# A change to a kernel

A Trainium2 kernel in Tile. Each change is traced through the code before it is run; then its result is given, and at the end why.

## The inputs

From the reference program:

~~~python
D_MODEL = 1024
BATCH = 1
SEQ = 128
DEPTH = 2
DEC_BATCH = 1
DEC_SEQ = 1024
PAST_LEN = 256
GRID_W = 64
N_MIXERS = 2
N_DIFF_LAYERS = (DEPTH + 1) // 2
N_SWA_LAYERS = DEPTH // 2
DIFF_HEADS = 8
DIFF_HD = 64
SWA_HEADS = 16
SWA_KV_HEADS = 4
SWA_GROUP = SWA_HEADS // SWA_KV_HEADS
SWA_HD = 64
ROT_DIM = 64
WINDOW = 128
BLOCK = 128
D_FF = -(-8 * D_MODEL // (3 * 256)) * 256
D_QKV_DIFF = 3 * DIFF_HEADS * 2 * DIFF_HD
D_QKV_SWA = (SWA_HEADS + 2 * SWA_KV_HEADS) * SWA_HD
ROPE_BASE = 10000.0
EPS = 1e-6
NEG_INF = -1e30
kernel_name = "hybrid_diff_swa_dit_step"
_drawn_inputs = setup_inputs
def setup_inputs(seed: int = 0) -> dict:
    key = jax.random.key(seed)
    ks = jax.random.split(key, 24)
    f32 = jnp.float32
    n = lambda k, s: jax.random.normal(k, s, f32)
    D = D_MODEL
    return {
        "x_prompt": n(ks[0], (BATCH, SEQ, D)),
        "x_sample": n(ks[1], (DEC_BATCH, DEC_SEQ, D)),
        "cache_diff_k": n(ks[2], (DEC_BATCH, N_DIFF_LAYERS, PAST_LEN, DIFF_HEADS, 2 * DIFF_HD)),
        "cache_diff_v": n(ks[3], (DEC_BATCH, N_DIFF_LAYERS, PAST_LEN, DIFF_HEADS, 2 * DIFF_HD)),
        "cache_swa_k": n(ks[4], (DEC_BATCH, N_SWA_LAYERS, PAST_LEN, SWA_KV_HEADS, SWA_HD)),
        "cache_swa_v": n(ks[5], (DEC_BATCH, N_SWA_LAYERS, PAST_LEN, SWA_KV_HEADS, SWA_HD)),
        "c": n(ks[6], (DEC_BATCH, D)),
        "c_ctx": n(ks[7], (D,)),
        "w_mod": n(ks[8], (DEPTH, D, 6 * D)) * (0.5 * D ** -0.5),
        "b_mod": n(ks[9], (DEPTH, 6 * D)) * 0.01,
        "norm_g": 1.0 + 0.05 * n(ks[10], (DEPTH, 4, D)),
        "w_qkv_diff": n(ks[11], (N_DIFF_LAYERS, D, D_QKV_DIFF)) * D ** -0.5,
        "diff_lambda": n(ks[12], (N_DIFF_LAYERS, 4, DIFF_HD)) * 0.1,
        "diff_subln_g": 1.0 + 0.05 * n(ks[13], (N_DIFF_LAYERS, 2 * DIFF_HD)),
        "w_o_diff": n(ks[14], (N_DIFF_LAYERS, DIFF_HEADS * 2 * DIFF_HD, D)) * (DIFF_HEADS * 2 * DIFF_HD) ** -0.5,
        "w_qkv_swa": n(ks[15], (N_SWA_LAYERS, D, D_QKV_SWA)) * D ** -0.5,
        "swa_sink": n(ks[16], (N_SWA_LAYERS, SWA_HEADS)) * 0.5,
        "w_o_swa": n(ks[17], (N_SWA_LAYERS, SWA_HEADS * SWA_HD, D)) * (SWA_HEADS * SWA_HD) ** -0.5,
        "w_gate": n(ks[18], (DEPTH, D, D_FF)) * D ** -0.5,
        "w_up": n(ks[19], (DEPTH, D, D_FF)) * D ** -0.5,
        "w_down": n(ks[20], (DEPTH, D_FF, D)) * D_FF ** -0.5,
    }
def setup_inputs(seed=0):
    import zlib
    import numpy as np
    out = dict(_drawn_inputs(seed))
    spreads = {}
    factors = {'diff_lambda': 2.93, 'diff_subln_g': 11.656, 'swa_sink': 8.0, 'cache_diff_k': 2.797}
    for name, (base, spread) in spreads.items():
        noise = np.random.default_rng([zlib.crc32(name.encode()), seed]).standard_normal(out[name].shape)
        drawn = base * np.exp(spread * noise) if base else spread * noise
        out[name] = __import__('jax').numpy.asarray(drawn.astype(out[name].dtype))
    for name, factor in factors.items():
        out[name] = (out[name] * factor).astype(out[name].dtype)
    return out
~~~

## The kernel

This version passes the check below. Parts that the changes do not touch are left out, as marked.

~~~python
import math
from contextlib import ExitStack
import concourse.bass as bass
import concourse.tile as tile
from concourse import mybir
from concourse.masks import make_identity
from concourse._compat import with_exitstack
F32 = mybir.dt.float32
F32R = mybir.dt.float32r
BF16 = mybir.dt.bfloat16
AF = mybir.ActivationFunctionType
ALU = mybir.AluOpType
# ... lines 13 to 15 left out
P = 128
D = 1024
KB = D // P
SEQ = 128
LAT = 1024
NTB = 9
TB_PROMPT = 8
PAST = 256
NCB = PAST // P
DFF = 2816
NDF = DFF // P
HD = 64
# ... lines 28 to 30 left out
SG = 4
# ... lines 32 to 38 left out
def hybrid_step(ctx: ExitStack, tc: tile.TileContext, x_prompt, x_sample, cache_diff_k, cache_diff_v,
# ... lines 40 to 54 left out
    const = ctx.enter_context(tc.tile_pool(name="const", bufs=1))
# ... lines 56 to 58 left out
    act.copy(out=ident_r, in_=ident)
    sel_f = const.tile([P, 2, 2], F32, name="sel_f")
    dve.memset(sel_f, 0.0)
    for cd in range(2):
        dve.memset(sel_f[:, cd, cd:cd + 1], 1.0)
    sel = const.tile([P, 2, 2], F32R, name="sel")
    act.copy(out=sel, in_=sel_f)
# ... lines 66 to 77 left out
            ps.tile([P, 512], F32, name="room", tag=tag, bufs=n)
        return ps
    def wsplit(raw, hi, lo, scale=None, eng=dve):
# ... lines 81 to 95 left out
    def sumsq(parts, junk):
        ss = small8("ss")
        c0 = 0
        for i, x in enumerate(parts):
            n = x.shape[-1]
            act.activation(out=junk[:, c0:c0 + n], in_=x, func=AF.Square, accum_out=ss[:, i:i + 1])
            c0 += n
        if len(parts) == 2:
            dve.tensor_tensor(out=ss[:, 0:1], in0=ss[:, 0:1], in1=ss[:, 1:2], op=ALU.add)
        return ss
# ... lines 106 to 111 left out
        return small.tile([P, 8], F32, name=name, tag="s1", bufs=8)
    def pre_norm(rs, xt, G, sh, xn, eng=pool):
        dve.scalar_tensor_tensor(out=xn, in0=xt, scalar=rs, in1=G, op0=ALU.mult, op1=ALU.mult)
        eng.tensor_tensor(out=xn, in0=xn, in1=sh, op=ALU.add)
    def post_norm(yv, rs, gg, xt, xo, t, eng=pool):
        n = xt.shape[-1] // len(yv)
        for i, y in enumerate(yv):
            cs = slice(i * n, (i + 1) * n)
            dve.scalar_tensor_tensor(out=t[:, cs], in0=y, scalar=rs, in1=gg[:, cs], op0=ALU.mult, op1=ALU.mult)
        eng.tensor_tensor(out=xo, in0=t, in1=xt, op=ALU.add)
    def turn_hT(ps, pos, xn, hT):
        for half in range(2):
# ... lines 124 to 134 left out
    class Mod:
        def __init__(self, sb, parts, bufs, tag="bc"):
            self.sb, self.parts, self.bufs, self.tag = sb, parts, bufs, tag
            self.cd = None
        def get(self, tb):
            if self.cd != cond_of(tb):
                self.cd = cond_of(tb)
                self.t = [bcast(self.sb, l, j, self.cd, self.tag, self.bufs) for l, j in self.parts]
            return self.t
    def alloc_hT(rooms):
        return [[new(rooms[2 * pos + f], [P, KB, P], F32R, "h" + "hl"[f]) for pos in range(NTB)] for f in range(2)]
    def rows_in(tiles, l, j, n0, n):
        br = next(tiles)
        dma(out=br, in_=b_mod[l:l + 1, j * D + n0:j * D + n0 + n].broadcast_to([2, n]))
        gi = {1: 0, 2: 1, 4: 2, 5: 3}.get(j)
        if gi is None:
            return br, None
        gr = next(tiles)
        dma(out=gr, in_=norm_g[l, gi:gi + 1, n0:n0 + n].broadcast_to([2, n]))
        return br, gr
    def rows_out(l, j, n0, n, r, br, gr):
        dve.tensor_tensor(out=br, in0=r, in1=br, op=ALU.add)
        if j in (1, 4):
            dve.scalar_tensor_tensor(out=br, in0=br, scalar=1.0, in1=gr, op0=ALU.add, op1=ALU.mult)
        elif gr is not None:
            dve.tensor_tensor(out=br, in0=br, in1=gr, op=ALU.mult)
        dma(out=mod_d[l, j, :, n0:n0 + n], in_=br)
    def row_tiles(sb, tag, bufs):
        while True:
            yield sb.tile([P, 512], F32, name="mrow", tag=tag, bufs=bufs)[0:2, :]
    def mod_task(sb, ps, l, j, ring):
        for half in range(2):
            n0 = j * D + half * 512
            acc = [sb.tile([P, 512], F32, name="macc", tag="macc", bufs=2) for _ in range(2)]
            for k2 in range(KB // 2):
                w = ring.raw([P, 2, 512], F32, "wmod")
                dma(out=w, in_=w_mod[l, k2 * 256:(k2 + 1) * 256, n0:n0 + 512].rearrange("(a p) n -> p a n", p=P))
                for a in range(2):
                    kb = 2 * k2 + a
                    for cd in range(2):
# ... lines 175 to 177 left out
                        else:
                            dve.scalar_tensor_tensor(out=acc[cd], in0=w[:, a, :], scalar=sc[:, kb, cd:cd + 1],
                                                     in1=acc[cd], op0=ALU.mult, op1=ALU.add)
                yield
            hl = []
            los = ring.raw([P, 2, 512], F32R, "mlo")
            for cd in range(2):
                hi, lo = sb.tile([P, 512], F32R, name="mhi", tag="mhl", bufs=2), los[:, cd, :]
                wsplit(acc[cd], hi, lo)
                hl.append((hi, lo))
            pre = rows_in(row_tiles(sb, "mrow", 2), l, j, half * 512, 512)
            yield
            r = ps.tile([2, 512], F32, name="mrow", tag="t", bufs=2)
            for cd in range(2):
                for i in range(2):
# ... lines 193 to 206 stand in the diff
                    a = macc[:, cd * 512:(cd + 1) * 512]
                    if kb == 0:
                        dve.tensor_scalar(out=a, in0=w, scalar1=sc[:, kb, cd:cd + 1], scalar2=None, op0=ALU.mult)
# ... lines 210 to 228 stand in the diff
                next(gen)
            except StopIteration:
                return
    def drain(gen):
        for _ in gen:
            pass
    def chain(*gens):
        for g in gens:
            yield from g
    class Start:
        def __init__(self, ps, sb, ring, hT):
            self.ps, self.sb, self.ring, self.hT = ps, sb, ring, hT
            self.xt, self.tp, self.bc, self.rows, self.rs = {}, {}, {}, {}, {}
        def modulation(self, hooks):
            ps, sb, ring = self.ps, self.sb, self.ring
            crows = sb.tile([16, P], F32, name="crows")
            pieces, raw = [(kb, j) for kb in range(KB) for j in (1, 0)], {}
            def fetch(i):
                for f in hooks.get(i, ((), ()))[0]:
                    f()
                kb, j = pieces[i]
                raw[i] = ring.w([P, D], F32, "wm0")
                dma(out=raw[i], in_=w_mod[0, kb * P:(kb + 1) * P, j * D:(j + 1) * D])
# ... lines 252 to 262 left out
            sch, scl = [sb.tile([P, KB, 2], F32R, name=f"sc{f}") for f in "hl"]
            wsplit(sc, sch, scl)
            rows = [[ps.tile([2, 512], F32, name="mrow0", tag="b", bufs=4) for _ in range(2)] for _ in range(2)]
            for i, (kb, j) in enumerate(pieces):
# ... lines 267 to 270 left out
                for n in range(2):
                    cs = slice(n * 512, (n + n1) * 512)
                    if n * n1 < 2:
                        wsplit(x[:, cs], hi[:, cs], w[:, cs])
                    cs = slice(n * 512, (n + 1) * 512)
# ... lines 276 to 288 left out
        def columns(self, j, rows, bg):
            cols, ps = self.cols, self.ps
            mrow = self.ring.w([P, D], F32, "mrow")[0:2, :]
# ... lines 292 to 332 left out
        def modulate(self, tb):
            cd, ts = cond_of(tb), []
# ... lines 335 to 370 left out
    class Ring:
        def __init__(self, raws, ws):
            self.rooms, self.n = (raws, ws), [0, 0]
        def take(self, i, shape, dt, name):
            rooms = self.rooms[i]
            pool_, tag, bufs = rooms[self.n[i] % len(rooms)]
            self.n[i] += 1
            return pool_.tile(shape, dt, name=name, tag=tag, bufs=bufs)
        def raw(self, shape, dt, name):
            return self.take(0, shape, dt, name)
        def w(self, shape, dt, name):
            return self.take(1, shape, dt, name)
    def new(room, shape=(P, D), dt=F32, name="room"):
        pool_, tag, bufs = room
        return pool_.tile(list(shape), dt, name=name, tag=tag, bufs=bufs)
    class Rooms:
        def __init__(self, rooms, lent=()):
            self.free, self.lent, self.of = list(rooms), set(lent), {}
        def take(self, shape=(P, D), dt=F32, name="room"):
            room = self.free.pop(0)
            t = new(room, shape, dt, name)
            self.of[id(t)] = (t, room)
# ... lines 393 to 401 stand in the diff
        return [(pool_, tag, 1) for tag in tags]
    class Wqkv:
        def __init__(self, l, ring, n, k2):
            self.ring, self.scale = ring, 0.125 if n < 2 else None
            self.x = ring.raw([P, 2, 512], F32, "wraw")
            w_ap = (w_qkv_diff[0] if l == 0 else w_qkv_swa[0])[k2 * 256:(k2 + 1) * 256, n * 512:(n + 1) * 512]
            dma(out=self.x, in_=w_ap.rearrange("(a p) n -> p a n", p=P))
        def split(self, eng=dve):
            self.hl = self.ring.w([P, 2, 512], F32R, "whi"), self.ring.w([P, 2, 512], F32R, "wlo")
            wsplit(self.x, *self.hl, self.scale, eng)
            return self
    class Qkv:
        def __init__(self, l, ps, sb, ring, hT):
            self.l, self.ps, self.sb, self.ring, self.hT = l, ps, sb, ring, hT
# ... lines 416 to 427 left out
        def mm(self, n, tb, k0=0, k1=KB, mid=()):
# ... lines 429 to 442 left out
        def split(self, key, x, g, dst, t0, eng=pool):
            xv = x[:, 0:g * HD].rearrange("p (g d) -> p g d", d=HD)
            st = self.sb.tile([P, 8, 2, HD], F32R, name="st", tag="st", bufs=3 - self.l)
            dve.tensor_copy(out=st[:, 0:g, 0, :], in_=xv)
            eng.tensor_tensor(out=st[:, 0:g, 1, :], in0=xv, in1=st[:, 0:g, 0, :].bitcast(F32), op=ALU.subtract)
            self.st[key] = (st, g, dst, t0)
# ... lines 449 to 526 left out
        def run(self, order, gens, hooks, g0=0):
            seq = [(n, tb) for n in order for tb in self.order]
            for i in range(len(seq) + 2):
# ... lines 530 to 541 left out
                if i < len(seq):
                    k, pos = divmod(i, NTB)
                    if k + 1 < len(order):
                        ws = self.ws.setdefault(order[k + 1], [])
# ... lines 546 to 658 left out
            wo = [[wo_pool.tile([P, D], F32R, name=f"wo{f}{kb}") for f in "hl"] for kb in range(KB)]
# ... lines 660 to 780 left out
    def swa_kv(sb, g, rooms=None):
# ... lines 782 to 786 left out
    def swa_q(sb, g, tbs, rooms=None):
# ... lines 788 to 892 left out
            wo = [[wo_pool.tile([P, D], F32R, name=f"wo{f}{kb}") for f in "hl"] for kb in range(KB)]
# ... lines 894 to 935 left out
    class SwaPrompts:
# ... lines 937 to 946 left out
        def load(self):
            rows = slice((NCB + TB_PROMPT) * P, (NCB + NTB) * P)
# ... lines 949 to 999 left out
        def hooks(self):
# ... lines 1001 to 1005 left out
    class OProj:
# ... lines 1007 to 1010 left out
        def early(self, what, *arg):
# ... lines 1012 to 1018 left out
        def stat(self, tb, half):
# ... lines 1020 to 1023 left out
            r, ss = self.r[tb], self.ss[tb]
# ... lines 1025 to 1031 left out
        def scale(self, tb):
            if self.l == 1:
                return
            r, ss, rs = self.r[tb], self.ss[tb], small8("rs8")
# ... lines 1036 to 1041 left out
        def begin(self, ps, wo, hT, room, bcs):
            self.ps, self.wo, self.hT, self.room, self.bcs = ps, wo, hT, room, bcs
            self.xts = rooms(self.l, self.pre, "Kq"[self.l])
        def mod(self, tb):
            cd = cond_of(tb)
# ... lines 1047 to 1056 left out
        def turn(self, tb):
# ... lines 1058 to 1060 left out
            for half in range(2):
# ... lines 1062 to 1068 left out
                else:
                    act.copy(out=o32[:, ks, :], in_=tp)
                pool_round(oh[:, ks, :], o32[:, ks, :])
                dve.tensor_tensor(out=ol[:, ks, :], in0=o32[:, ks, :], in1=oh[:, ks, :].bitcast(F32), op=ALU.subtract)
        def proj(self, tb, n):
            oh, ol = self.ohl[tb]
            a = self.ps.tile([P, 512], F32, name="oacc", tag="b", bufs=4)
            self.acc.setdefault(tb, []).append(a)
            for kb in range(KB):
                hi, lo = [w[:, n * 512:(n + 1) * 512] for w in self.wo[kb]]
                pe.matmul(a, lhsT=oh[:, kb, :], rhs=hi, start=(kb == 0), stop=False)
                pe.matmul(a, lhsT=oh[:, kb, :], rhs=lo, start=False, stop=False)
                pe.matmul(a, lhsT=ol[:, kb, :], rhs=hi, start=False, stop=(kb == KB - 1))
        def norms(self, tb, part):
# ... lines 1083 to 1094 stand in the diff
            if 0 <= i < NTB and (what, i, *arg) not in self.done:
                getattr(self, what)(OORDER[i], *arg)
        def step(self, i, hooks):
            for k, what, *arg in (
                    (0, "load_x"), (1, "turn"), (3 - self.l, "load"), (-1, "norms", 0), (2, "stat", 0), (2, "stat", 1),
                    (0, "proj", 0), *(((None, 0), (2, "scale")), ((None, 0), (2, "scale")))[self.l],
                    (-1, "norms", 1), (-1, "norms", 2), (0, "proj", 1), (None, 1)):
                if k is None:
                    for f in hooks.get((i, what), ()):
                        f()
                else:
                    self.do(i + k, what, *arg)
# ... lines 1107 to 1109 left out
    class Halves:
# ... lines 1111 to 1113 left out
        def lay(self, part, rooms):
            for name in self.NAMES:
                for f, d in enumerate((self.hi, self.lo)):
                    d[name, part] = new(next(rooms), [P, 4, PARTS[part]], F32R, name + "hl"[f])
        def turned(self, xn):
            tps = []
            for half in range(2):
                tp = self.ps.tile([P, 4, P], F32, name="tp_n", tag="u", bufs=2)
                for j in range(4):
                    kb = half * 4 + j
                    pe.transpose(tp[:, j, :], xn[:, kb * P:(kb + 1) * P], ident)
                tps.append(tp)
            return tps
        def first(self, part, c, a, raw):
            for i, name in enumerate(("B11", "B21")):
                act.copy(out=self.hi[name, part][:, :, c:c + a[i].shape[-1]], in_=a[i])
                dve.tensor_copy(out=raw[:, i], in_=a[i])
        def second(self, part, c, b, raws):
            n = b[0].shape[-1]
            r1, r2, r3 = raws
            B11, B21, T1, T2, B22, T = r1[:, 0], r1[:, 1], r2[:, 0], r2[:, 1], r3[:, 0], r3[:, 1]
# ... lines 1135 to 1160 stand in the diff
                tps = self.turned(x)
                if i == 0:
                    raws.append(new(rooms[0], [P, 2, 4, n], F32, "raw"))
                    self.first(part, c, [tp[:, :, 0:n] for tp in tps], raws[0])
                if i == len(xs) - 1:
                    raws += [new(r, [P, 2, 4, n], F32, "raw") for r in rooms[1:]]
                    self.second(part, c, [tp[:, :, P - n:P] if n < P else tp for tp in tps], raws)
    NORMS = ("00 01 02 10 11 12 20 21 22 30 31 32").split()
# ... lines 1169 to 1191 stand in the diff
                u = w[d, "u"] = rooms.take((P, D), F32R, "fhl")
                act.copy(out=u[:, 0:512], in_=A22)
                dve.tensor_tensor(out=u[:, 512:D], in0=A22, in1=u[:, 0:512].bitcast(F32), op=ALU.subtract)
                rooms.give(w[d, "r", 1])
            else:
                i = {"g": 0, "a": "s0", "b": "s1"}[what[1]]
                raw, t = w[d, "r", i], rooms.take((P, D), F32R, "f" + what[0])
                w[d, what[0], i] = t
                if what[0] == "h":
                    act.copy(out=t, in_=raw)
                else:
                    dve.tensor_tensor(out=t, in0=raw, in1=w[d, "h", i].bitcast(F32), op=ALU.subtract)
                    rooms.give(raw)
        PRODUCTS = (("X", 0, 0, "B11"), ("Z", 0, 1, "B21"), ("X", "s0", 1, "T2"), ("Y", "s1", 0, "T3"),
                    ("X", "s0", 0, "T1"), ("X", "s1", 1, "B22"), ("Y", 1, 1, "T4"))
        DONE = {1: 0, 4: "s0", 5: "s1"}
        PREP = (("s0",), ("s1", "hg"), ("lg", "ha"), ("la", "hb"), ("lb",), ("u",), ())
        def product(self, d, k, part):
            to, i, half, name = self.PRODUCTS[k]
            n = PARTS[part]
            acc = self.acc
            first = k in (0, 1, 3)
            more = {} if first else {"skip_group_check": True}
# ... lines 1215 to 1220 stand in the diff
            else:
                hi, lo = [self.w[d, f, i][:, half * 512:(half + 1) * 512] for f in "hl"]
            hi, lo = [x.rearrange("p (a n) -> p a n", n=P) for x in (hi, lo)]
            xh, xl = self.hv.hi[name, part], self.hv.lo[name, part]
            for kb in range(4):
                pe.matmul(o, lhsT=hi[:, kb, :], rhs=xh[:, kb, :], start=(first and kb == 0), stop=False, **more)
                pe.matmul(o, lhsT=hi[:, kb, :], rhs=xl[:, kb, :], start=False, stop=False, **more)
                pe.matmul(o, lhsT=lo[:, kb, :], rhs=xh[:, kb, :], start=False, stop=(kb == 3),
                          **more)
            self.sums(d, k, part)
        def post(self, name, part):
            t = self.pt.tile([P, 320], F32, name=name, tag=name, bufs=2 if name == "U4" else 3)
            return t[:, 0:PARTS[part]]
        def sums(self, d, k, part):
            acc, t, n = self.acc, self.sums_of.setdefault(part, {}), PARTS[part]
            X, Y, Z = [acc[to, part][:, 0:n] if (to, part) in acc else None for to in "XYZ"]
            if k == 0:
                t["1"] = self.post("s1", part)
                act.copy(out=t["1"], in_=X)
            elif k == 1:
                dve.tensor_tensor(out=t["1"], in0=Z, in1=t["1"], op=ALU.add)
            elif k == 2:
                t["2"] = self.post("U2", part)
                act.copy(out=t["2"], in_=X)
                act.activation(out=t["1"], in_=t["1"], func=AF.Silu)
# ... lines 1246 to 1256 stand in the diff
                pool.tensor_tensor(out=t["1"], in0=t["1"], in1=t["2"], op=ALU.mult)
                self.store(d, t["1"], part, 0)
        def store(self, d, x, part, half):
            for t0, t1, c in A_COLS[part, half]:
                dma(out=a_d[d * P:(d + 1) * P, c:c + t1 - t0], in_=x[:, t0:t1])
        def free(self, d, k):
            if k in self.DONE:
                self.rooms.give(*[self.w[d, f, self.DONE[k]] for f in "hl"])
# ... lines 1265 to 1279 stand in the diff
                        self.free(0, k)
                        self.ahead(1, k)
                elif d < NDF - 1:
                    for k in range(7):
                        for part in range(2):
# ... lines 1285 to 1292 stand in the diff
                        for k in range(7):
                            self.product(d, k, part)
                            if part:
                                self.free(d, k)
                                for f in ahead[k] if k < len(ahead) else ():
                                    f()
        def ahead(self, d, k):
            for what in self.PREP[k]:
                self.prep(d, what)
            if k == 6 and d + 1 < NDF:
                self.fetch(d + 1)
        def load_w(self, g, d):
            rooms, c, n = self.rooms, g * 3 * P, 3 * P
            x, a = rooms.take(name="fraw"), rooms.take(name="araw")
            dma(out=x, in_=w_down[self.l, d * P:(d + 1) * P, :])
            dma(out=a[:, 0:n], in_=a_d[d * P:(d + 1) * P, c:c + n])
            h, lo, ahl = [rooms.take((P, D), F32R, name) for name in ("fh", "fl", "ahl")]
            act.copy(out=h, in_=x)
            dve.tensor_tensor(out=lo, in0=x, in1=h.bitcast(F32), op=ALU.subtract)
            act.copy(out=ahl[:, n:2 * n], in_=a[:, 0:n])
            dve.tensor_tensor(out=ahl[:, 0:n], in0=a[:, 0:n], in1=ahl[:, n:2 * n].bitcast(F32), op=ALU.subtract)
            rooms.give(x, a)
            self.w[g, d] = h, lo, ahl
        def down(self, g, d, j):
            hi, lo, av = self.w[g, d]
            c = (j if g < 2 else (j + 1) % 3) * P
            al, ah = [av[:, f * 384 + c:f * 384 + c + P] for f in range(2)]
            for n in range(2):
                if d == 0:
                    self.acc[j, n] = self.ps.tile([P, 512], F32, name="dacc", tag="bt"[j // 2], bufs=(4, 2)[j // 2])
                cs, acc = slice(n * 512, (n + 1) * 512), self.acc[j, n]
                pe.matmul(acc, lhsT=ah, rhs=hi[:, cs], start=(d == 0), stop=False)
                pe.matmul(acc, lhsT=ah, rhs=lo[:, cs], start=False, stop=False)
                pe.matmul(acc, lhsT=al, rhs=hi[:, cs], start=False, stop=(d == NDF - 1))
        def out(self, g, j):
            tb = GROUPS[g][j]
            y = self.ys[tb] = new(self.yx[j], name="yacc")
            act.copy(out=y[:, 0:512], in_=self.acc[j, 0])
            dve.tensor_copy(out=y[:, 512:D], in_=self.acc[j, 1])
        def downs(self, mods, yx, hT, ahead=()):
# ... lines 1333 to 1347 stand in the diff
                    if 1 <= d <= len(NORMS):
                        part, j = [int(x) for x in NORMS[d - 1]]
                        if part < 2 or self.l == 0:
# ... lines 1351 to 1359 stand in the diff
                if g == 2 and d == 17:
                    self.mod(TB_PROMPT)
            for j in range(3):
                for d in range(NDF - self.nlast, NDF):
                    self.down(2, d, j)
                self.last(j)
        def last(self, j):
# ... lines 1367 to 1369 left out
            else:
# ... lines 1371 to 1374 left out
                for i in range(2):
                    cs = slice(i * 512, (i + 1) * 512)
# ... lines 1377 to 1381 left out
        def mod(self, tb):
            cd = cond_of(tb)
# ... lines 1384 to 1406 left out
    junk = const.tile([P, D], F32, name="junk")
    class Layer:
        def __init__(self, l, pre, s1_all=None):
# ... lines 1410 to 1413 left out
        def begin(self, stack):
            l, op, self.stack, self.low = self.l, self.op, stack, ExitStack()
            self.ps = gemm_psum(stack.enter_context(psum(f"gp{l + 1}")))
            H = self.H = ring_rooms(stack.enter_context(sbuf(f"H{l}", "left")), [f"h{i}" for i in range(18)])
            L = self.L = ring_rooms(self.low.enter_context(sbuf(f"L{l}", "left")), [f"l{i}" for i in range(9 + l)])
            f = self.f = Ffn(l, self.ps)
            pp = (Prompts, SwaPrompts)[l](H, self.ps, self.s1_all)
            hooks = pp.hooks()
            hooks[-1, 1] = [lambda: op.mod(0), pp.load][::1 - 2 * l]
            where = dict(zip(("x0", "x1", "x2", "x3"), H[14:]))
            where.update(zip(("x4", "w0", "w1", "w2", "w3", "r1", "b0", "b1", "b2"), L))
            self.temps = L[8 + l:]
            def pair(part, c, *tbs):
                rooms = [where[f"x{OORDER.index(tb) % 5}"] for tb in tbs]
                f.hv.pair(part, c, [op.xn[tb] for tb in tbs], [*rooms, *self.temps][:3])
# ... lines 1429 to 1454 stand in the diff
            with ExitStack() as high:
                R = high.enter_context(sbuf(f"R{l}", "right"))
                n = 4 * PARTS[1]
                names = [f"t{i}" for i in range(14)]
                for tag in names:
                    R.tile([P, n], F32, name="room", tag=tag, bufs=1)
                f.hv.lay(1, iter([(R, tag, 1) for tag in names]))
                macc = self.L[9] if l else ring_rooms(R, ["macc"])[0]
                mroom = [macc, (R, "mw", 2), (R, "mw", 2)]
                R.tile([P, 512], F32, name="room", tag="mw", bufs=2)
                self.temps = [macc, (R, "mw", 2)]
                pt = high.enter_context(sbuf(f"pt{l}", "right"))
# ... lines 1467 to 1478 stand in the diff
            mods = [H[12:15], H[15:18]] if l == 0 else [cut[0:1], cut[1:2]]
            hT = alloc_hT(H) if l == 0 else None
# ... lines 1481 to 1488 stand in the diff
        gemm_psum(ps)
        hT = alloc_hT(ring_rooms(hp, [f"h{i}" for i in range(2 * NTB)]))
        ring = Ring([(wq, "raw", 4)], [(wq, "w", 12)])
        with ExitStack() as early, sbuf("qkv") as sb:
            st = early.enter_context(sbuf("st", "right"))
            q = Qkv(0, ps, sb, ring, hT)
            first = Start(ps, st, ring, hT)
            ws = q.ws[0] = []
            begin = {6: ([lambda: first.load(0)], []), 8: ([], [lambda: first.norm(0)]),
                     12: ([], [lambda: first.turn(0, 0), lambda: first.turn(0, 1)])}
            hooks = {i: ([], [lambda i=i: first.norm(i + 3), lambda i=i: first.load(i + 4)],
                         lambda i=i: first.rest(i + 1)) for i in range(NTB)}
            hooks[20] = ([], [lambda: small_params(st)])
# ... lines 1502 to 1507 left out
            with tc.manual_schedule(engines=ENGINES | {mybir.EngineType.SP}):
# ... lines 1509 to 1524 left out
                first.stat(2)
                first.keep(1)
                first.spread(0)
                first.keep(0)
                first.norm(2)
                q.mm(0, 0, 4, 8)
            with tc.manual_schedule(engines=ENGINES):
                q.run([0, 1, 2, 4, 3, 5], [chain(*[mod_task(st, ps, 0, j, ring) for j in (2, 3, 4)]), q.cache_steps()],
                      hooks, NTB)
    s1_all = const.tile([P, NTB, DH], F32, name="s1_all")
    mid = ExitStack()
    la = Layer(0, pre0, s1_all)
    la.wo_tiles = diff_attention(la.op, s1_all, la.wp, *pre0)
# ... lines 1538 to 1553 stand in the diff
            q.ws[2] = w2
            def steps(x):
                return [lambda t=t: f.turn(GROUPS[2][int(t[1])]) if t[0] == "t" else f.norm(int(t[0]), GROUPS[2][int(t[1])])
                        for t in x.split()]
            hooks = {i: (steps(a), steps(b)) for i, (a, b) in enumerate((
                ("", "00 01 02 10"), ("", "11 12 20"), ("", "21 22 30"), ("", "31 32"), ("t0", "t1"), ("t2", "")))}
            def preload():
                pre1.extend((swa_kv(pre1[0], 0, rooms1), swa_q(pre1[0], 0, (0, 1), rooms1)))
            hooks[21] = ([], [preload])
            hooks[25] = ([], [lambda: act.activation(out=small8("t8")[:, 0:1], in_=eps_t, func=AF.Exp)])
            with tc.manual_schedule(engines=ENGINES):
                q.run([2, 0, 1], [q.cache_steps()], hooks, NTB)
    mid.close()
    la = Layer(1, pre1)
    la.wo_tiles = swa_attention(la.op, la.wp, *pre1)
# ... lines 1569 to 1578 left out
def _tables():
# ... lines 1580 to 1591 left out
    lay = lambda a: np.ascontiguousarray(a.reshape(8, P, HD).transpose(1, 0, 2))
# ... lines 1593 to 1595 left out
def kernel(**inputs):
# ... lines 1597 to 1603 left out
    for name, a in given.items():
        arrays[f"in_{name}_dram"] = a
        args.append(nc.dram_tensor(f"in_{name}_dram", a.shape, mybir.dt.from_np(a.dtype), kind="ExternalInput").ap())
    for i, (shape, dtype) in enumerate(_OUTS):
        dt = mybir.dt.from_np(_np.dtype(dtype))
        args.append(nc.dram_tensor(f"out_{i}_dram", shape, dt, kind="ExternalOutput").ap())
# ... lines 1610 to 1613 left out
~~~

## The check

Each version is built for the chip and then run in the instruction-level simulator with its race detector on. The run must end, and the outputs must be finite and agree with the reference within bounds. A version can fail by a data race, a semaphore race, a deadlock, NaN or inf, wrong values, a read of memory that it has not written, or a refusal by the build. The simulator fills memory that was never written with NaN and refuses most reads of bytes that still belong to an earlier tile. Tile gives a tile its slot at its first write; tiles of one tag take their slots in the order in which the code first writes them, while other ready work may be reordered; a deadlock over slots is found when the kernel is built.

## Change 1, to the kernel above

~~~diff
--- before.py
+++ after.py
@@ -193,14 +193,16 @@
                     pe.matmul(r, lhsT=sel[:, cd, :], rhs=hl[cd][i], start=(cd + i == 0), stop=(cd + i == 2))
             rows_out(l, j, half * 512, 512, r, *pre)
             yield
-    def mod_task_lean(ps, l, j, mroom, rooms):
-        for half in range(2):
+    def mod_tasks_lean(ps, tasks, mroom, rooms, rows):
+        out, n = None, 0
+        for l, j, half in [(*t, half) for t in tasks for half in range(2)]:
             n0 = j * D + half * 512
             macc = new(mroom[0], name="macc")
             ws = []
             for kb in range(KB):
-                while len(ws) < min(kb + 2, KB):
-                    ws.append(new(mroom[1:][len(ws) % 2], [P, 512], F32, "wmod"))
+                while len(ws) < min(kb + len(mroom) - 1, KB):
+                    ws.append(new(mroom[1 + n % (len(mroom) - 1)], [P, 512], F32, "wmod"))
+                    n += 1
                     dma(out=ws[-1], in_=w_mod[l, (len(ws) - 1) * P:len(ws) * P, n0:n0 + 512])
                 w = ws[kb]
                 for cd in range(2):
@@ -210,19 +212,24 @@
                     else:
                         dve.scalar_tensor_tensor(out=a, in0=w, scalar=sc[:, kb, cd:cd + 1], in1=a, op0=ALU.mult,
                                                  op1=ALU.add)
-                yield kb == KB - 1
-            pre = rows_in(iter([junk[0:2, i * 512:(i + 1) * 512] for i in range(2)]), l, j, half * 512, 512)
-            hi, lo = [rooms.take((P, D), F32R, "mhl") for _ in range(2)]
-            act.copy(out=hi, in_=macc)
-            dve.tensor_tensor(out=lo, in0=macc, in1=hi.bitcast(F32), op=ALU.subtract)
-            r = ps.tile([2, 512], F32, name="mrow", tag="u", bufs=2)
-            for cd in range(2):
-                for i, x in enumerate((hi, lo)):
-                    pe.matmul(r, lhsT=sel[:, cd, :], rhs=x[:, cd * 512:(cd + 1) * 512], start=(cd + i == 0),
-                              stop=(cd + i == 2))
-            rooms.give(hi, lo)
-            rows_out(l, j, half * 512, 512, r, *pre)
-            yield False
+                if kb == 0 and out:
+                    out()
+                yield
+            pre = rows_in(iter([rows[0:2, i * 512:(i + 1) * 512] for i in range(2)]), l, j, half * 512, 512)
+            hl = [rooms.take((P, D), F32R, "mhl") for _ in range(2)]
+            act.copy(out=hl[0], in_=macc)
+            dve.tensor_tensor(out=hl[1], in0=macc, in1=hl[0].bitcast(F32), op=ALU.subtract)
+            def out(l=l, j=j, half=half, pre=pre, hl=hl):
+                r = ps.tile([2, 512], F32, name="mrow", tag="u", bufs=2)
+                for cd in range(2):
+                    for i, x in enumerate(hl):
+                        pe.matmul(r, lhsT=sel[:, cd, :], rhs=x[:, cd * 512:(cd + 1) * 512], start=(cd + i == 0),
+                                  stop=(cd + i == 2))
+                rooms.give(*hl)
+                rows_out(l, j, half * 512, 512, r, *pre)
+            yield
+        out()
+        yield
     def step(gen, n=1):
         for _ in range(n):
             try:
@@ -393,9 +400,12 @@
             return t
         def give(self, *ts):
             for t in ts:
-                room = self.of.pop(id(t))[1]
-                if room not in self.lent:
+                room = self.of.pop(id(t), (t, None))[1]
+                if room and room not in self.lent:
                     self.free.append(room)
+        def retire(self, rooms):
+            self.lent.update(rooms)
+            self.free = [r for r in self.free if r not in self.lent]
     def ring_rooms(pool_, tags):
         for tag in tags:
             pool_.tile([P, D], F32, name="room", tag=tag, bufs=1)
@@ -1083,12 +1093,12 @@
             gg, G, sh = self.mod(tb)
             if part == 0:
                 self.xn[tb] = self.room(f"x{OORDER.index(tb) % 5}", [P, D], F32, "xn")
-                self.ss[tb] = sumsq(self.acc[tb], self.xn[tb])
+                self.ss[tb] = sumsq(self.acc[tb], junk)
             elif part == 1:
                 rs, x = rstd(self.ss[tb]), self.xt[tb]
                 post_norm(self.acc[tb], rs, gg, x, x, self.xn[tb], dve if OORDER.index(tb) < 2 else pool)
                 dma(out=x_d[tb * P:(tb + 1) * P, :], in_=x)
-                self.ss[tb] = sumsq([x], self.xn[tb])
+                self.ss[tb] = sumsq([x], junk)
             else:
                 pre_norm(rstd(self.ss[tb]), self.xt[tb], G, sh, self.xn[tb], dve)
         def do(self, i, what, *arg):
@@ -1135,26 +1145,22 @@
             cs = slice(c, c + n)
             def high(name, x):
                 act.copy(out=self.hi[name, part][:, :, cs], in_=x)
-            def low(eng, name, x):
-                eng.tensor_tensor(out=self.lo[name, part][:, :, cs], in0=x,
+            def low(name, x):
+                dve.tensor_tensor(out=self.lo[name, part][:, :, cs], in0=x,
                                   in1=self.hi[name, part][:, :, cs].bitcast(F32), op=ALU.subtract)
             dve.tensor_tensor(out=T1, in0=b[0], in1=B11, op=ALU.subtract)
             act.copy(out=B22, in_=b[1])
             dve.tensor_tensor(out=T, in0=B22, in1=b[0], op=ALU.subtract)
             high("T1", T1)
-            pool.tensor_tensor(out=T2, in0=B22, in1=T1, op=ALU.subtract)
+            dve.tensor_tensor(out=T2, in0=B22, in1=T1, op=ALU.subtract)
             high("T3", T)
-            low(dve, "B11", B11)
-            low(dve, "T3", T)
             high("B22", B22)
             high("T2", T2)
-            pool.tensor_tensor(out=T, in0=B21, in1=T2, op=ALU.subtract)
-            low(dve, "B21", B21)
-            low(dve, "T2", T2)
+            low("T3", T)
+            dve.tensor_tensor(out=T, in0=B21, in1=T2, op=ALU.subtract)
             high("T4", T)
-            low(dve, "T1", T1)
-            low(pool, "B22", B22)
-            low(pool, "T4", T)
+            for name, x in (("B11", B11), ("B21", B21), ("T1", T1), ("T2", T2), ("B22", B22), ("T4", T)):
+                low(name, x)
         def pair(self, part, c, xs, rooms):
             raws, n = [], P if len(xs) == 2 else P // 2
             for i, x in enumerate(xs):
@@ -1169,23 +1175,29 @@
     class Ffn:
         def __init__(self, l, ps):
             self.l, self.ps = l, ps
-            self.lead, self.nlast = 2 + l, 3 + l
+            self.lead, self.nlast = 3, 3 + l
             self.hv = Halves(ps)
             self.w, self.ss, self.xt, self.ys, self.mods = {}, {}, {}, {}, {}
         def fetch(self, d):
             for i, w in ((0, w_gate), (1, w_up)):
-                t = self.w[d, "r", i] = self.rooms.take(name="fraw")
+                if (d, "r", i) not in self.w:
+                    self.w[d, "r", i] = self.rooms.take(name="fraw")
+                t = self.w[d, "r", i]
                 dma(out=t.rearrange("p (a n) -> p a n", n=P),
                     in_=w[self.l, :, d * P:(d + 1) * P].rearrange("(a p) n -> p a n", p=P))
         def prep(self, d, what):
             w, rooms = self.w, self.rooms
             A11, A12, A21, A22 = [w[d, "r", i][:, k * 512:(k + 1) * 512] for i in range(2) for k in range(2)]
             if what == "s0":
-                s = w[d, "r", "s0"] = rooms.take(name="fsum")
+                if (d, "r", "s0") not in w:
+                    w[d, "r", "s0"] = rooms.take(name="fsum")
+                s = w[d, "r", "s0"]
                 pool.tensor_tensor(out=s[:, 0:512], in0=A21, in1=A22, op=ALU.add)
                 pool.tensor_tensor(out=s[:, 512:D], in0=s[:, 0:512], in1=A11, op=ALU.subtract)
             elif what == "s1":
-                s = w[d, "r", "s1"] = rooms.take(name="fsum")
+                if (d, "r", "s1") not in w:
+                    w[d, "r", "s1"] = rooms.take(name="fsum")
+                s = w[d, "r", "s1"]
                 pool.tensor_tensor(out=s[:, 0:512], in0=A11, in1=A21, op=ALU.subtract)
                 pool.tensor_tensor(out=s[:, 512:D], in0=A12, in1=w[d, "r", "s0"][:, 512:D], op=ALU.subtract)
             elif what == "u":
@@ -1215,6 +1227,7 @@
             if first:
                 tag, bufs = {"X": ("b", 4), "Y": ("t", 2), "Z": ("u", 2)}[to]
                 acc[to, part] = self.ps.tile([P, 512], F32, name="gu" + to, tag=tag, bufs=bufs)
+                self.acc_d[to, part] = d
             o = acc[to, part][:, 0:n]
             if i == 1:
                 hi, lo = [self.w[d, "u"][:, f * 512:(f + 1) * 512] for f in range(2)]
@@ -1246,11 +1259,14 @@
             elif k == 4:
                 t["4"] = self.post("U4", part)
                 act.copy(out=t["4"], in_=X)
+            if k in (3, 4) and "4" in t and self.acc_d.get(("Y", part)) == d:
                 dve.tensor_tensor(out=t["4"], in0=Y, in1=t["4"], op=ALU.add)
-            elif k == 5:
+                del self.acc_d["Y", part]
+                t["c"] = t.pop("4")
+            if k == 5:
                 t["s"] = self.post("sg", part)
                 act.activation(out=t["s"], in_=X, func=AF.Silu)
-                pool.tensor_tensor(out=t["s"], in0=t["s"], in1=t["4"], op=ALU.mult)
+                pool.tensor_tensor(out=t["s"], in0=t["s"], in1=t["c"], op=ALU.mult)
                 self.store(d, t["s"], part, 1)
             elif k == 6:
                 dve.tensor_tensor(out=t["2"], in0=Y, in1=t["2"], op=ALU.add)
@@ -1265,15 +1281,15 @@
             elif k == 6:
                 self.rooms.give(self.w[d, "u"])
         def begin(self, rooms):
-            self.rooms, self.acc, self.sums_of = rooms, {}, {}
+            self.rooms, self.acc, self.acc_d, self.sums_of = rooms, {}, {}, {}
         def up(self, tasks, mroom, late, pt, ahead):
             self.pt = pt
-            gen, hold = chain(*[mod_task_lean(self.ps, *t, mroom, self.rooms) for t in tasks]), False
+            gen = mod_tasks_lean(self.ps, tasks, mroom, self.rooms, junk)
             for d in range(NDF):
                 if d == 0:
-                    for k in range(7):
+                    for i, k in enumerate((0, 1, 2, 4, 3, 5, 6)):
                         self.product(0, k, 0)
-                        for f in late[k] if k < len(late) else ():
+                        for f in late[i] if i < len(late) else ():
                             f()
                     for k in range(7):
                         self.product(0, k, 1)
@@ -1285,8 +1301,8 @@
                             self.product(d, k, part)
                         self.free(d, k)
                         self.ahead(d + 1, k)
-                        if not hold or len(self.rooms.free) >= 2:
-                            hold = next(gen, False)
+                        if k in ((0, 2, 4, 6), (0, 2, 4, 5, 6))[(d + 1) % 2]:
+                            next(gen, None)
                 else:
                     assert next(gen, None) is None
                     for part in range(2):
@@ -1333,15 +1349,16 @@
             self.yx, self.hT, self.mroom = yx, hT, mods
             steps = [(g, d) for g in range(3) for d in range(NDF)]
             for i, (g, d) in enumerate(steps):
-                if i + self.lead < len(steps):
-                    self.load_w(*steps[i + self.lead])
                 if g < 2 or d < NDF - self.nlast:
                     for j in range(3):
                         self.down(g, d, j)
+                        if d == NDF - 1:
+                            self.out(g, j)
                     self.rooms.give(*self.w[g, d])
-                if g == 2:
-                    for f in dict(ahead).get(d, ()):
-                        f()
+                if i + self.lead < len(steps):
+                    self.load_w(*steps[i + self.lead])
+                for f in dict(ahead).get((g, d), ()):
+                    f()
                 if (g, d) == (0, 1):
                     self.mod(0)
                 if g:
@@ -1351,9 +1368,6 @@
                             self.norm(part, GROUPS[g - 1][j])
                     if self.l == 0 and d in (12, 14, 16):
                         self.turn(GROUPS[g - 1][(d - 12) // 2])
-                if d == NDF - 1 and g < 2:
-                    for j in range(3):
-                        self.out(g, j)
                 if d == 17:
                     for j in range(3):
                         self.load_x(GROUPS[g][j], j)
@@ -1429,26 +1443,34 @@
                 if part:
                     f.rooms.free += rooms
             self.pair = pair
-            for k, c, tbs in (((5, 0), 0, (0, 4)), ((6, 0), P, (1, 5))):
+            for k, c, tbs in (((5, 1), 0, (0, 4)), ((6, 1), P, (1, 5))):
                 hooks.setdefault(k, []).append(lambda c=c, tbs=tbs: pair(0, c, *tbs))
-            hooks[5, 0].insert(0, lambda: f.hv.lay(0, iter(H)))
+            hooks[5, 1].insert(0, lambda: f.hv.lay(0, iter(H)))
             def room(tag, shape, dt, name):
                 return new(where[tag], shape, dt, name)
             with tc.manual_schedule(engines=ENGINES):
                 op.begin(self.ps, self.wo_tiles, None, room, ("b0", "b1", "b2")[0:2 + l])
-                for i in range(-2, NTB - 1):
+                tags = ["r1", "w2", "w3", "w0", "w1"]
+                f.begin(Rooms([where[tag] for tag in tags], self.temps if l else ()))
+                def first():
+                    f.w[0, "r", 1], f.w[0, "r", "s0"], f.w[0, "r", "s1"] = op.xo[1], op.xo[0], op.xts[1]
+                    f.fetch(0)
+                def prep(*whats):
+                    for what in whats:
+                        f.prep(0, what)
+                hooks[7, 0] = [first]
+                hooks[8, 0] = [lambda: prep("s0", "hg")]
+                hooks[8, 1] = [lambda: prep("s1", "lg")]
+                for i in range(-2, NTB):
                     op.step(i, hooks)
-                tags = ["w2", "r1", "w3", "w0", "w1", "b0", "b1", "b2"]
-                f.begin(Rooms([where[tag] for tag in tags]))
-                f.fetch(0)
-                op.step(NTB - 1, hooks)
+                f.rooms.free.insert(0, self.temps[0])
                 op.norms(TB_PROMPT, 0)
-                for what in ("s0", "s1", "hg"):
-                    f.prep(0, what)
+                prep("hb", "ha", "la")
                 op.norms(TB_PROMPT, 1)
+                prep("lb")
                 op.norms(TB_PROMPT, 2)
-                for what in ("lg", "ha", "la", "hb", "lb", "u"):
-                    f.prep(0, what)
+                f.rooms.free += [where["b0"], where["b1"]] + [where["b2"]] * l
+                prep("u")
             self.wo.close()
         def ffn(self, tasks):
             l, f, op, H = self.l, self.f, self.op, self.H
@@ -1467,12 +1489,12 @@
                 late = [[lambda: self.pair(1, 0, 2, 6), lambda: f.fetch(1)], (), [lambda: self.pair(1, P, 3, 7)], (),
                         [lambda: self.pair(1, 2 * P, TB_PROMPT)]]
                 def switch():
-                    self.old, f.rooms = f.rooms, Rooms(H[0:12], () if l else H)
+                    self.old, f.rooms = f.rooms, Rooms(H[0:12], () if l else H[12:])
                     f.rooms.of = self.old.of
                 ahead = [(), (), [switch]] + [[lambda d=d: f.load_w(0, d)] for d in range(f.lead)]
                 with tc.manual_schedule(engines=ENGINES):
                     f.up(tasks, mroom, late, pt, ahead)
-        def down(self, stack, ahead=lambda ring: ()):
+        def down(self, stack, ahead=lambda ring: {}, tasks=()):
             l, f, H = self.l, self.f, self.H
             R = ring_rooms(stack.enter_context(sbuf(f"D{l}", "right")), [f"d{i}" for i in range(18)])
             yx, cut = R[0:6], R[6:16] if l == 0 else R[6:8]
@@ -1481,8 +1503,15 @@
             rest = [r for r in R[6:] if r not in cut]
             self.ring = Ring(cut[0:2], cut[2:] + rest + yx)
             f.rooms.free += [r for r in self.old.free if r not in H] + rest
+            steps = ahead(self.ring)
+            if l == 0:
+                steps.setdefault((0, 8), []).append(lambda: f.rooms.retire(H))
+                spare = Rooms(cut[4:6])
+                gen = mod_tasks_lean(self.ps, tasks, [cut[0], *cut[1:4]], spare, new(cut[6]))
+                for i in range(2 * NDF):
+                    steps.setdefault(divmod(i, NDF), []).append(lambda: next(gen, None))
             with tc.manual_schedule(engines=ENGINES):
-                f.downs(mods, yx, hT, ahead(self.ring))
+                f.downs(mods, yx, hT, steps)
             self.low.close()
     before0, before1 = ExitStack(), ExitStack()
     with psum("gp0") as ps, sbuf("hT0", "left") as hp, sbuf("wq0", "left") as wq:
@@ -1538,16 +1567,16 @@
     la.begin(mid)
     before0.close()
     f = la.f
-    la.ffn([(0, 5), (1, 0), (1, 1), (1, 2), (1, 3), (1, 4)])
+    la.ffn([(0, 5), (1, 1), (1, 0), (1, 2)])
     pre1 = [before1.enter_context(sbuf("pre1", "right"))]
     rooms1 = swa_rooms(pre1[0])
     w2 = []
     with ExitStack() as early:
         def ahead(ring):
-            steps = {2 * k2 + 8: [lambda k2=k2: w2.append(Wqkv(1, ring, 2, k2))] for k2 in range(4)}
-            steps.update({2 * k2 + 11: [lambda k2=k2: w2[k2].split()] for k2 in range(4)})
+            steps = {(2, 2 * k2 + 8): [lambda k2=k2: w2.append(Wqkv(1, ring, 2, k2))] for k2 in range(4)}
+            steps.update({(2, 2 * k2 + 11): [lambda k2=k2: w2[k2].split()] for k2 in range(4)})
             return steps
-        la.down(early, ahead)
+        la.down(early, ahead, [(1, 3), (1, 4)])
         with sbuf("qkv1") as sb:
             q = Qkv(1, la.ps, sb, la.ring, f.hT)
             q.tables()
~~~

### Trace

1. The hunks, in order.
- `mod_tasks_lean`: one generator over all tasks; `wmod` rotates over `mroom[1:]` by `n`; the `sel` matmuls into `r` (PSUM tag "u", 2 bufs), `rooms.give(*hl)` and `rows_out` are deferred to `kb == 0` of the next half; `br`/`gr` sit in `rows`.
- `Rooms.give` ignores unknown tiles; `retire` is new.
- `OProj.norms`: the Square output goes to `junk`.
- `Halves.second`: Pool work moves to DVE, reordered.
- `Ffn`: `lead` = 3; `fetch`/`prep` reuse preset tiles; `acc_d` is new; the Y + `t["4"]` sum fires at k = 3 or 4.
- `up`: d = 0, part 0 runs k in order 0,1,2,4,3,5,6; the generator steps 4 or 5 times per d.
- `downs`: `out` follows `down` directly; `load_w` follows `give`; hooks keyed `(g, d)`.
- `Layer.begin`: pair hooks move to (5,1), (6,1); `fetch(0)` and four preps run inside steps 7 and 8 on `op.xo[1]`, `op.xo[0]`, `op.xts[1]`.
- `switch`: lent rooms become `H[12:]` for l = 0.
- `Layer.down`: a second generator on `cut[0:7]`; `retire(H)` at (0,8).
- Tasks (1,3), (1,4) move to the down phase.

2. Generator count in `up`. Each half yields 8 + 1 = 9 times; four tasks give 72 + 1 = 73 yields. For d = 1..20, even d gives 5 steps and odd d gives 4: 90 steps. 90 ≥ 73, so the generator is spent before the assert, which would hold anyway since every yield is None. Layer 1's task list is left out.

3. Does the deferred `out` read overwritten data? It reads `hl`, which stays taken until `rooms.give(*hl)` inside `out`, and `pre` in `junk[0:2]`. The next `rows_in` comes after the kb loop, so after `out()` at `kb == 0`. The new `macc` is written at `kb == 0` after `act.copy(out=hl[0], in_=macc)` and the subtract were traced. The `sumsq(..., junk)` of `OProj.norms` belongs to `begin`, before `up`. In the down phase `rows` is `new(cut[6])`, apart from `junk`. The defaults `l=l, j=j, half=half` pin the closure.

4. PSUM tag "u". `r` is now allocated after a k step in which both parts' products and sums were traced. Z is written and read within k = 1 (`in0=Z`), so no Z is live across a step and a slot comes free.

5. Rooms in `up`: `hl` now holds two rooms over two generator steps, and the `len(self.rooms.free) >= 2` guard is gone. Before `up`: 5 + 1 + 2 = 8 rooms for l = 0; the takes that stay are hg, lg, hb, ha, la, lb (six, all that are free), then b0, b1 arrive and u takes one. What `late` adds hangs on `pair` lines partly left out, so the total cannot be formed.

6. `f.rooms.free.insert(0, self.temps[0])`: `temps[0]` is `L[8 + l]`, taken by "hb" of d = 0. `pair` reads `self.temps` at call time; `ffn` rebinds it to `[macc, (R, "mw", 2)]`, so for l = 0 the late pairs do not collide with "hb". The pairs at (5,1), (6,1) finish with it earlier in trace order. For l = 1 it is lent and never returns; `macc = self.L[9]` is reused by late pair 0 at i = 0, only when `[*rooms, *self.temps][:3]` reaches it, which it does with two tbs. The new raw tile in L[9] needs the slot of "h s1" of d = 0, whose last reads are product k = 5 of part 1. Part 1 products read `hv[..., 1]`, which `second` of this pair writes through that raw tile: `raws += [new(r, ...) for r in rooms[1:]]`.

7. Following step 6 with numbers. For l = 1, `L` has 10 rooms; `where` zips nine names over L[0..8]; `temps = L[9:]` = [L[9]]. After the loop the free list gets L[9] at its head, and `prep("hb", ...)` takes it: `w[0,"h","s1"]` lives in L[9], bufs 1. In `ffn`, `self.temps = [macc, ...]` with `macc = self.L[9]`. `late[0]` runs `self.pair(1, 0, 2, 6)`: rooms = [x of tb 2, x of tb 6, L[9]]. At i = 1, `raws` gains tiles in rooms[1] and rooms[2]; r3 in L[9] is written by `act.copy(out=B22, in_=b[1])`. The earlier tile in L[9] is read by products k = 3 and 5 of both parts, traced later. Product (0,3,1) reads `hi["T3",1]`, made from `T` in r3. So r3 waits for the release of "h s1", which waits for a matmul that needs r3: a cycle, provided the rooms list is as printed. The lines `rooms = [where[...] for tb in tbs]` and `[*rooms, *self.temps][:3]` are printed, as is `macc = self.L[9] if l else ...`.

8. Testing step 7 against the free list. Is "hb" the taker? `take` pops index 0, and `prep("hb", "ha", "la")` begins with "hb", i = "s1": yes. Is `self.temps[0]` L[9]? `self.temps = L[8 + l:]` with l = 1 and `range(9 + l)` gives [l9]. For l = 0 it gives [l8], which is also the ninth zip entry "b2", unused there as `("b0","b1","b2")[0:2]`. The tag "l9" has one buffer. The lent set `self.temps if l else ()` keeps L[9] from returning after `free(0, 5)`, which protects the later `macc`, but not the late pairs that precede it. `f.begin` and `self.temps` see no printed rebinding between line 1465 and `late`; lines 1467 to 1478 appear only in part, with the `pt` set-up left out.

9. Which pairs touch rooms[2]? `pair(1, 0, 2, 6)` and `pair(1, P, 3, 7)` use L[9]; `pair(1, 2P, TB_PROMPT)` has one tb, rooms = [x, macc, mw], and uses L[9] as rooms[1]. All three run before part 1 of d = 0, while "h s1" is still needed by (0,3,1) and (0,5,1). The conflict stands three times over.

10. `sums` reorder. For d = 0, part 0: k = 4 sets `t["4"]`, `acc_d` has no Y yet; k = 3 sets Y and the sum fires. In normal order k = 3 finds no "4" (popped), k = 4 fires. X accumulates k = 0, 2, 4, 5 in the same order. `late[4]` now follows k = 3, harmlessly.

11. `second` reorder. `low("T3", T)` and `high("T3", T)` precede the overwrite of `T`; every `low` follows its `high`. All operands but `b[0]`, `b[1]` are SBUF; one PSUM input each.

12. Down phase. The generator needs 37 of 44 steps, ending at (1,14); `ring` takes `cut` from (2,8) on, after it. The readers of `mod_d[1,3]`, `mod_d[1,4]` are left out; `mods` for l = 0 sits in H, not `cut`. `hT` rooms in H are first written from (1,12), after `retire` at (0,8) and three steps of drain; `H[12:]` stays lent. Writers and last readers of `op.xo`, and the writer of `op.xts` (`load_x`), are left out.

13. Weighing. Layer 0 shows no fault in the printed lines; the room count is open and an empty list would stop the build first. In layer 1 the single slot "l9" holds `w[0,"h","s1"]` while the late pairs need it to produce the part 1 operands of the very matmuls that release it. That holds on every schedule, and a slot deadlock is found at build. The forecast is a deadlock.

Verdict before the run: it deadlocks (chance of passing: 14 in 100).

### Result

The version deadlocked.

~~~text
DeadlockException: Deadlock detected!
Tile fraw_29262 (needed by I-29264, InstDMACopy from kernel.py::1323) is waiting for a slot of tag 'h0' of pool 'H1' (bufs=1); all of that tag's slots are held by B11h_23576.
Tile fraw_29316 (needed by I-29318, InstDMACopy from kernel.py::1323) is waiting for a slot of tag 'h10' of pool 'H1' (bufs=1); all of that tag's slots are held by T3h_23586.
Tile fraw_29288 (needed by I-29290, InstDMACopy from kernel.py::1323) is waiting for a slot of tag 'h5' of pool 'H1' (bufs=1); all of that tag's slots are held by B22l_23581.
Tile fraw_24368 (needed by I-24369, InstDMACopy from kernel.py::1186) is waiting for a slot of tag 'l1' of pool 'L1' (bufs=1); all of that tag's slots are held by fh_23951.
Tile fraw_24370 (needed by I-24371, InstDMACopy from kernel.py::1186) is waiting for a slot of tag 'l2' of pool 'L1' (bufs=1); all of that tag's slots are held by fl_23953.
Tile guZ_24077 (needed by I-24078, InstMatmult from kernel.py::1239) is waiting for a slot of tag 'u' of pool 'gp2' (bufs=2); all of that tag's slots are held by tp_n_24044, tp_n_24049.
Tile raw_24055 (needed by I-24057, InstTensorCopy from kernel.py::1152) is waiting for a slot of tag 'l9' of pool 'L1' (bufs=1); all of that tag's slots are held by fh_23949.
If the tiles on a line above must be live at the same time, raise bufs= for their tag or give some of them another tag.
  line 1639, in kernel: with tile.TileContext(nc, schedule_with_timeline_sim=True) as tc:
~~~

## Trying a fix

Step 7 found it: `fh_23949` on `l9` is hb, `raw_24055` the late pair's raw; `guZ_24077` behind `tp_n_24044` and `tp_n_24049` is a consequence. `f.rooms.free.insert(0, self.temps[0])` set it off. Layer 1 must keep `l9` out and postpone `lb` until a bcast room frees.

~~~diff
--- before.py
+++ after.py
@@ -1464,12 +1464,12 @@
                 for i in range(-2, NTB):
                     op.step(i, hooks)
-                f.rooms.free.insert(0, self.temps[0])
+                if l == 0:
+                    f.rooms.free.insert(0, self.temps[0])
                 op.norms(TB_PROMPT, 0)
                 prep("hb", "ha", "la")
                 op.norms(TB_PROMPT, 1)
-                prep("lb")
                 op.norms(TB_PROMPT, 2)
                 f.rooms.free += [where["b0"], where["b1"]] + [where["b2"]] * l
-                prep("u")
+                prep("lb", "u")
             self.wo.close()
         def ffn(self, tasks):
~~~

In layer 1, hb, ha and la take w0, w1 and r1; lb and u take b0 and b1, leaving b2. Seven of eight rooms are then held, and the late pairs find `l9` released by the earlier pairs. `fetch(1)` finds b2 plus two pair rooms, and the later takes never empty the list. Layer 0 keeps its room assignment. A second fault may hide behind the deadlock, in the preset tiles or the new down-phase generator, whose lines are partly left out. Chance of passing: 70 in 100.

The patched version passed the check.

The run confirms that the slot deadlock is gone and that nothing behind it failed; the patched version was not run on a chip. The patch cures the fault. It gives up `l9` as a layer 1 weight room and, in both layers, `lb` before the last norm; layer 0 did not need that. "Layer 1 must keep `l9` out" is too strong: another room for `macc`, if SBUF has space for one, would break this cycle too. The "down-phase generator" is printed whole.

## Why change 1 failed

The code gives the rule: a tag with bufs=1 cannot hold two tiles that must be live together. In the kernel before the change, `macc = self.L[9] if l` already gave that room to the late pairs, but the `Rooms` list held eight other tags. No weight tile could land in it, so the room had nothing to release that waited for a late pair.

On a chip. The build stops while the instructions are being ordered, so no program exists and nothing reaches a chip.

The trace in hindsight. Steps 7 and 8 decided it.

Step 12's "ending at (1,14)" holds: the hooks of `downs` step the generator once per i from 0, the 37th step is i = 36, and `divmod(36, 22)` is (1,14). Two remarks on what is printed are false. Step 5 says that the `pair` lines are partly left out; they are printed, and `if part: f.rooms.free += rooms` adds 2 + 2 + 1 = 5 rooms over the three late pairs. Step 8 says that lines 1467 to 1478 appear only in part and that the `pt` set-up is left out; the diff prints all twelve lines, and the `pt = ...` line stands just before them. Neither remark touches the cycle.

The open room count of steps 5 and 13 is settled: no take found a list empty, since tracing reached scheduling in the failing version and the patched version passed. Steps 2 and 12 rested partly on left-out lines and said so; the patched version keeps that code.

To carry over. When a change puts a bufs=1 room into a free list, find every other name bound to that room and check that no use of the tile that holds the room waits, directly or through other work, for a tile that is to take the room after it.
